# Start-up reordering: derived vector constants moved into `setup_vecs`, the interleaving of the first norm with the raw S5 input product, and half-column weight loads for the first gate tiles

A Trainium2 kernel in Tile, reviewed for correctness before it was run.

## The reference

~~~python
import math
import jax, jax.numpy as jnp
from jax import lax
import numpy as np
D_MODEL = 1024
BATCH = 1
SEQ = 1024
DEPTH = 1
RWKV_WIDTH = D_MODEL // 2
RWKV_HEAD = 64
RWKV_HEADS = RWKV_WIDTH // RWKV_HEAD
DECAY_RANK = 64
AAA_RANK = 64
GATE_RANK = 128
RWKV_SPLITS = (RWKV_WIDTH, 2 * RWKV_WIDTH, 3 * RWKV_WIDTH,
               3 * RWKV_WIDTH + DECAY_RANK, 3 * RWKV_WIDTH + DECAY_RANK + AAA_RANK)
N_RWKV_COLS = 3 * RWKV_WIDTH + DECAY_RANK + AAA_RANK + GATE_RANK
LNX_EPS = 64e-5
S5_WIDTH = D_MODEL // 2
S5_GROUP = 16
S5_GROUPS = S5_WIDTH // S5_GROUP
S5_STATE = 64
STEP_MIN = 1e-3
STEP_MAX = 1e-1
N_IN_COLS = N_RWKV_COLS + S5_WIDTH + 2 * D_MODEL
D_FF = 256 * ((8 * D_MODEL // 3 + 255) // 256)
CONV_WIDTH = 3
NORM_EPS = 1e-6
kernel_name = 'hybrid_rwkv7_s5_gated_merge_convffn'
def rms_norm(x, g):
    xf = x.astype(jnp.float32)
    y = xf * lax.rsqrt(jnp.mean(xf * xf, axis=-1, keepdims=True) + NORM_EPS)
    return y.astype(x.dtype) * g
def token_shift(p, mu):
    prev = jnp.pad(p, ((0, 0), (1, 0), (0, 0)))[:, :-1]
    return p + (prev - p) * mu
def wkv7_scan(r, decay, k, v, a_vec, b_vec):
    bsz, _, nh, n = r.shape
    def step(S, inp):
        r_t, w_t, k_t, v_t, a_t, b_t = inp
        sa = jnp.einsum('bhij,bhj->bhi', S, a_t)
        S = (S * w_t[:, :, None, :] + sa[..., None] * b_t[:, :, None, :]
             + v_t[..., None] * k_t[:, :, None, :])
        return S, jnp.einsum('bhij,bhj->bhi', S, r_t)
    xs = tuple(jnp.moveaxis(t, 1, 0) for t in (r, decay, k, v, a_vec, b_vec))
    S0 = jnp.zeros((bsz, nh, n, n), jnp.float32)
    _, ys = lax.scan(step, S0, xs)
    return jnp.moveaxis(ys, 0, 1)
def rwkv7_branch(p, mu, w0, w2, a0, a2, g2, k_k, k_a, r_k, lnx_w, lnx_b):
    dtype = p.dtype
    f32 = jnp.float32
    bsz, L, _ = p.shape
    p = token_shift(p.astype(f32), mu.astype(f32))
    r, k, v, wd, ad, gd = jnp.split(p, RWKV_SPLITS, axis=-1)
    w = -jax.nn.softplus(-(w0 + jnp.tanh(wd) @ w2)) - 0.5
    decay = jnp.exp(-jnp.exp(w))
    a = jax.nn.sigmoid(a0 + ad @ a2)
    g = jax.nn.sigmoid(gd) @ g2
    hs = (bsz, L, RWKV_HEADS, RWKV_HEAD)
    kk = (k * k_k).reshape(hs)
    kk = kk / jnp.maximum(jnp.linalg.norm(kk, axis=-1, keepdims=True), 1e-12)
    k = k * (1.0 + (a - 1.0) * k_a)
    rh, kh, vh = r.reshape(hs), k.reshape(hs), v.reshape(hs)
    ah = a.reshape(hs)
    y = wkv7_scan(rh, decay.reshape(hs), kh, vh, -kk, kk * ah)
    mean = jnp.mean(y, axis=-1, keepdims=True)
    var = jnp.mean(jnp.square(y - mean), axis=-1, keepdims=True)
    y = ((y - mean) * lax.rsqrt(var + LNX_EPS)).reshape(bsz, L, RWKV_WIDTH) * lnx_w + lnx_b
    bonus = jnp.sum(rh * kh * r_k, axis=-1, keepdims=True) * vh
    y = (y + bonus.reshape(bsz, L, RWKV_WIDTH)) * g
    return y.astype(dtype)
def s5_combine(left, right):
    a_i, b_i = left
    a_j, b_j = right
    return a_j * a_i, a_j * b_i + b_j
def s5_branch(u, a_re, a_im, b_re, b_im, c_re, c_im, d, log_step, w_glu, b_glu):
    f32 = jnp.float32
    bsz, L, _ = u.shape
    lam = lax.complex(a_re.astype(f32), a_im.astype(f32))
    dt = jnp.exp(log_step.astype(f32))[:, None]
    a_bar = jnp.exp(lam * dt)
    b_bar = ((a_bar - 1.0) / lam)[..., None] * lax.complex(b_re.astype(f32), b_im.astype(f32))
    c = lax.complex(c_re.astype(f32), c_im.astype(f32))
    ug = u.astype(f32).reshape(bsz, L, S5_GROUPS, S5_GROUP)
    bu = jnp.einsum('gpc,blgc->blgp', b_bar, ug.astype(jnp.complex64))
    a_elems = jnp.broadcast_to(a_bar, (1, L, S5_GROUPS, S5_STATE))
    _, states = lax.associative_scan(s5_combine, (a_elems, bu), axis=1)
    y = jnp.real(jnp.einsum('gcp,blgp->blgc', c, states)) + d.astype(f32).reshape(S5_GROUPS, S5_GROUP) * ug
    y = jax.nn.gelu(y.reshape(bsz, L, S5_WIDTH)).astype(u.dtype)
    return y * jax.nn.sigmoid(y @ w_glu + b_glu)
def conv_ffn(h, w_up, conv_w, conv_b, w_down):
    L = h.shape[1]
    z = h @ w_up
    zp = jnp.pad(z, ((0, 0), (CONV_WIDTH - 1, 0), (0, 0)))
    z = conv_b + sum(conv_w[j] * zp[:, j:j + L] for j in range(CONV_WIDTH))
    gate, val = jnp.split(z, 2, axis=-1)
    return (jax.nn.gelu(gate) * val) @ w_down
def setup_inputs(seed: int = 0) -> dict:
    key = jax.random.key(seed)
    ks = jax.random.split(key, 40)
    f32 = jnp.float32
    Ld, W, G, P, C, F = DEPTH, RWKV_WIDTH, S5_GROUPS, S5_STATE, S5_GROUP, D_FF
    def nrm(k, shape, scale):
        return jax.random.normal(k, shape, f32) * scale
    def gain(k, shape):
        return 1.0 + 0.05 * jax.random.normal(k, shape, f32)
    n = jnp.arange(P, dtype=f32)
    return {
        'x': nrm(ks[0], (BATCH, SEQ, D_MODEL), 1.0),
        'norm_mix_pre': gain(ks[1], (Ld, D_MODEL)),
        'norm_mix_post': gain(ks[2], (Ld, D_MODEL)),
        'norm_ffn_pre': gain(ks[3], (Ld, D_MODEL)),
        'norm_ffn_post': gain(ks[4], (Ld, D_MODEL)),
        'w_in': nrm(ks[5], (Ld, D_MODEL, N_IN_COLS), D_MODEL ** -0.5),
        'b_gate': nrm(ks[6], (Ld, 2 * D_MODEL), 0.02),
        'rwkv_shift_mu': jax.random.uniform(ks[7], (Ld, N_RWKV_COLS), f32, 0.0, 1.0),
        'rwkv_w0': jax.random.uniform(ks[8], (Ld, W), f32, -6.0, -1.0),
        'rwkv_w2': nrm(ks[9], (Ld, DECAY_RANK, W), 0.1 * DECAY_RANK ** -0.5),
        'rwkv_a0': nrm(ks[10], (Ld, W), 0.1),
        'rwkv_a2': nrm(ks[11], (Ld, AAA_RANK, W), 0.1 * AAA_RANK ** -0.5),
        'rwkv_g2': nrm(ks[12], (Ld, GATE_RANK, W), GATE_RANK ** -0.5),
        'rwkv_k_k': 0.85 + 0.05 * jax.random.normal(ks[13], (Ld, W), f32),
        'rwkv_k_a': gain(ks[14], (Ld, W)),
        'rwkv_r_k': nrm(ks[15], (Ld, RWKV_HEADS, RWKV_HEAD), 0.3),
        'rwkv_lnx_w': gain(ks[16], (Ld, W)),
        'rwkv_lnx_b': nrm(ks[17], (Ld, W), 0.02),
        's5_a_re': -0.5 + 0.01 * jax.random.normal(ks[18], (Ld, G, P), f32),
        's5_a_im': math.pi * n + 0.01 * jax.random.normal(ks[19], (Ld, G, P), f32),
        's5_b_re': nrm(ks[20], (Ld, G, P, C), (2 * C) ** -0.5),
        's5_b_im': nrm(ks[21], (Ld, G, P, C), (2 * C) ** -0.5),
        's5_c_re': nrm(ks[22], (Ld, G, C, P), P ** -0.5),
        's5_c_im': nrm(ks[23], (Ld, G, C, P), P ** -0.5),
        's5_d': nrm(ks[24], (Ld, S5_WIDTH), 1.0),
        's5_log_step': jax.random.uniform(ks[25], (Ld, G), f32, math.log(STEP_MIN), math.log(STEP_MAX)),
        's5_w_glu': nrm(ks[26], (Ld, S5_WIDTH, S5_WIDTH), S5_WIDTH ** -0.5),
        's5_b_glu': nrm(ks[27], (Ld, S5_WIDTH), 0.02),
        'w_branch_rwkv': nrm(ks[28], (Ld, W, D_MODEL), W ** -0.5),
        'w_branch_s5': nrm(ks[29], (Ld, S5_WIDTH, D_MODEL), S5_WIDTH ** -0.5),
        'w_out': nrm(ks[30], (Ld, D_MODEL, D_MODEL), D_MODEL ** -0.5),
        'ffn_w_up': nrm(ks[31], (Ld, D_MODEL, 2 * F), D_MODEL ** -0.5),
        'ffn_conv_w': nrm(ks[32], (Ld, CONV_WIDTH, 2 * F), CONV_WIDTH ** -0.5),
        'ffn_conv_b': nrm(ks[33], (Ld, 2 * F), 0.02),
        'ffn_w_down': nrm(ks[34], (Ld, F, D_MODEL), F ** -0.5),
    }
def reference(x, norm_mix_pre, norm_mix_post, norm_ffn_pre, norm_ffn_post, w_in, b_gate,
              rwkv_shift_mu, rwkv_w0, rwkv_w2, rwkv_a0, rwkv_a2, rwkv_g2, rwkv_k_k, rwkv_k_a,
              rwkv_r_k, rwkv_lnx_w, rwkv_lnx_b, s5_a_re, s5_a_im, s5_b_re, s5_b_im, s5_c_re,
              s5_c_im, s5_d, s5_log_step, s5_w_glu, s5_b_glu, w_branch_rwkv, w_branch_s5, w_out,
              ffn_w_up, ffn_conv_w, ffn_conv_b, ffn_w_down):
    for l in range(DEPTH):
        h = rms_norm(x, norm_mix_pre[l])
        proj = h @ w_in[l]
        p_rwkv = proj[..., :N_RWKV_COLS]
        u_s5 = proj[..., N_RWKV_COLS:N_RWKV_COLS + S5_WIDTH]
        gates = jax.nn.sigmoid(proj[..., N_RWKV_COLS + S5_WIDTH:] + b_gate[l])
        g_rwkv, g_s5 = jnp.split(gates, 2, axis=-1)
        o_rwkv = rwkv7_branch(p_rwkv, rwkv_shift_mu[l], rwkv_w0[l], rwkv_w2[l], rwkv_a0[l],
                              rwkv_a2[l], rwkv_g2[l], rwkv_k_k[l], rwkv_k_a[l], rwkv_r_k[l],
                              rwkv_lnx_w[l], rwkv_lnx_b[l]) @ w_branch_rwkv[l]
        o_s5 = s5_branch(u_s5, s5_a_re[l], s5_a_im[l], s5_b_re[l], s5_b_im[l], s5_c_re[l],
                         s5_c_im[l], s5_d[l], s5_log_step[l], s5_w_glu[l], s5_b_glu[l]) @ w_branch_s5[l]
        mixed = (g_rwkv * o_rwkv + g_s5 * o_s5) @ w_out[l]
        x = x + rms_norm(mixed, norm_mix_post[l])
        h = rms_norm(x, norm_ffn_pre[l])
        f = conv_ffn(h, ffn_w_up[l], ffn_conv_w[l], ffn_conv_b[l], ffn_w_down[l])
        x = x + rms_norm(f, norm_ffn_post[l])
    return x
_drawn_inputs = setup_inputs
def setup_inputs(seed=0):
    import zlib
    import numpy as np
    out = dict(_drawn_inputs(seed))
    spreads = {}
    factors = {'b_gate': 8.0,
     'rwkv_w2': 8.0,
     'rwkv_lnx_b': 4.523,
     's5_a_re': 200.0,
     's5_b_glu': 8.0,
     'ffn_conv_b': 3.498,
     's5_a_im': 34.624,
     's5_b_re': 47.568,
     's5_b_im': 47.296,
     's5_c_re': 47.68,
     's5_c_im': 47.44,
     's5_log_step': 37.888}
    for name, (base, spread) in spreads.items():
        noise = np.random.default_rng([zlib.crc32(name.encode()), seed]).standard_normal(out[name].shape)
        drawn = base * np.exp(spread * noise) if base else spread * noise
        out[name] = __import__('jax').numpy.asarray(drawn.astype(out[name].dtype))
    for name, factor in factors.items():
        out[name] = (out[name] * factor).astype(out[name].dtype)
    return out
~~~

## The kernel before

This version passed the check below.

Parts that the change does not touch are left out, as marked.

~~~python
import math
from contextlib import ExitStack
import numpy as np
import concourse.bass as bass
import concourse.tile as tile
from concourse import mybir
F32 = mybir.dt.float32
F32R = mybir.dt.float32r
I32 = mybir.dt.int32
AF = mybir.ActivationFunctionType
ALU = mybir.AluOpType
AX = mybir.AxisListType
PSUM = bass.MemoryType.PSUM
DRAM = bass.MemoryType.DRAM
D = 1024
T = 1024
NK = D // 128
NH = 8
HD = 64
FT = 22
CDEC = math.exp(-0.5)
MAGIC = 1.5 * 2.0 ** 23
TWO_PI = 2.0 * math.pi
HS = (slice(0, 64), slice(64, 128))
SIN_SCALE = 6.2831845
VEC = {}
# ... lines 27 to 33 left out
NVEC = _o
CST = {}
# ... lines 36 to 40 left out
NCST = _o
# ... lines 42 to 60 left out
class Kern:
# ... lines 62 to 72 left out
    def t4(self, shape):
        return self.s5p.tile(list(shape), F32, tag="T4", name=self.nm("t4"), bufs=NT4)
    def t2(self, dt=F32, shape=(128, 512)):
        return self.work.tile(list(shape), dt, tag="T2", name=self.nm("t2"))
    def ev(self, shape=(128, 512)):
        return self.evp.tile(list(shape), F32, tag="ev", name=self.nm("ev"))
    def mmp(self):
        return self.ps.tile([128, 1024], F32, tag="mm", name=self.nm("mm"), bufs=2)
    def gmp(self):
# ... lines 82 to 84 left out
        return self.ps.tile([128, 512], F32, tag="gm", name=self.nm("gm"), bufs=self.ngm)
    def rp(self, shape=(128, 512)):
        return self.ps.tile(list(shape), F32, tag="rp", name=self.nm("rp"), bufs=2)
    def chp(self, par=None):
        tag = "ch" if par is None else f"ch{par}"
        return self.ps.tile([128, 512], F32, tag=tag, name=self.nm("ch"), bufs=2)
    def chk(self, bufs=2):
        return self.psx.tile([128, 1024], F32, tag="chk", name=self.nm("chk"), bufs=bufs)
    def chb(self):
        return self.psx.tile([128, 512], F32, tag="chb", name=self.nm("chb"), bufs=2)
    def vec(self, name, i):
        o, _ = VEC[name]
        return self.vecs[:, o + i:o + i + 1]
    def cst(self, name):
        o, n = CST[name]
        return self.csts[:, o:o + n]
    def rsqrt(self, x, n, tag):
        nc = self.nc
        V = nc.vector
        y = self.small.tile([128, n], F32, tag=tag + "y", name=self.nm("rsy"), bufs=2)
        h = self.small.tile([128, n], F32, tag=tag + "h", name=self.nm("rsh"), bufs=2)
# ... lines 106 to 113 left out
    def load_w(self, *srcs):
        nc = self.nc
        wh, wl = [], []
        with self.tc.high_priority(HPW):
            for src in srcs:
                for o in range(0, src.shape[1], 512):
                    n = min(512, src.shape[1] - o)
                    h = self.wp.tile([128, 512], F32R, tag="wh", name=self.nm("wh"), bufs=NWH)
                    l = self.wp.tile([128, 512], F32R, tag="wl", name=self.nm("wl"), bufs=NWL)
                    f = self.wp.tile([128, 512], F32, tag="wf", name=self.nm("wf"), bufs=NWF)
# ... lines 124 to 155 left out
    def drive(self, lanes):
        lanes = [[prio, gen, 0.0] for prio, gen in lanes]
        while lanes:
            for lane in lanes:
# ... lines 160 to 162 left out
                if ready() if callable(ready) else ready <= self.now:
                    with self.tc.high_priority(prio):
                        r = next(gen, None)
                    if r is None:
# ... lines 167 to 177 left out
    def background(self):
        while self.fill and not self.pause:
            with self.tc.high_priority(self.fill_prio):
                c = next(self.fill[0], None)
            if c is not None:
# ... lines 183 to 196 left out
    def hsplit(self, x, k, hp, half=False, eng=None):
        hi = hp.tile([128, 512], F32R, tag=f"hh{k}", name=self.nm("hh"), bufs=1)
        lo = hp.tile([128, 512], F32R, tag=f"hl{k}", name=self.nm("hl"), bufs=1)
# ... lines 200 to 205 left out
    def tm(self):
        return self.nrt.tile([128, 512], F32, tag="Tm", name=self.nm("tm"), bufs=NTM)
    def tx(self):
        return self.nrm.tile([128, 512], F32, tag="Tx", name=self.nm("tx"), bufs=NTX)
    def square_into(self, acc, x):
        sq = self.tm()
        self.nc.scalar.activation(sq, x, AF.Square)
        if acc is not None:
            self.nc.vector.tensor_tensor(sq, sq, acc, ALU.add)
        return sq
    def rstd(self, ss, eps, scale):
        v = self.small.tile([128, 4], F32, tag="rv", name=self.nm("rv"), bufs=2)
        self.nc.vector.tensor_scalar(v, ss[:, :4], scale, eps, ALU.mult, ALU.add)
        return self.rsqrt(v, 4, "nr")
    def spread(self, bc, y):
        for tb in range(4):
            self.nc.tensor.matmul(bc[:, tb * 128:(tb + 1) * 128], y[:, tb:tb + 1].to_broadcast([128, 128]),
                                  self.cst("ident"), start=tb == 0, stop=True, skip_group_check=True)
    def setup(self):
        nc = self.nc
        self.vecs = self.const.tile([128, NVEC], F32, name="vecs")
        self.csts = self.const.tile([128, NCST], F32, name="csts")
        nc.gpsimd.dma_start(self.csts[:, 0:128], self.a["cst"][:, 0:128])
        o, n = VEC["g_mix_pre"]
        nc.scalar.dma_start(self.vecs[:, o:o + n], self.a["vec"][:, o:o + n])
        for x, y in ((0, o), (o + n, NVEC)):
            if y > x:
                nc.gpsimd.dma_start(self.vecs[:, x:y], self.a["vec"][:, x:y])
        self.ones1 = self.const.tile([128, 1], F32, name="ones1")
        nc.gpsimd.memset(self.ones1, 1.0)
        self.last = self.const.tile([128, 14], F32, name="last")
        self.edge = self.const.tile([128, 4 * FT], F32, name="edge")
        self.hpi = self.const.tile([128, 1], F32, name="hpi")
        nc.gpsimd.memset(self.hpi, math.pi / 2)
        o, n = VEC["mu"]
        self.mu1 = self.const.tile([128, n], F32, name="mu1")
        nc.vector.tensor_scalar(self.mu1, self.vecs[:, o:o + n], -1.0, 1.0, ALU.mult, ALU.add)
        self.hb = {}
        for name in ("b_gate", "w0", "a0", "b_glu"):
            o, n = VEC[name]
            t = self.const.tile([128, n], F32, name="hb_" + name)
            nc.vector.tensor_scalar(t, self.vecs[:, o:o + n], 0.5, None, ALU.mult)
            self.hb[name] = t
        o, n = VEC["k_a"]
        self.ka_h = self.const.tile([128, n], F32, name="ka_h")
        self.ka_1 = self.const.tile([128, n], F32, name="ka_1")
        nc.vector.tensor_scalar(self.ka_h, self.vecs[:, o:o + n], 0.5, None, ALU.mult)
        nc.vector.tensor_scalar(self.ka_1, self.vecs[:, o:o + n], -0.5, 1.0, ALU.mult, ALU.add)
    def s5_setup(self):
        nc, V = self.nc, self.nc.vector
        c = self.s5c
        a = self.a
        self.s5 = s = {}
        with self.tc.tile_pool(reuse_waits="tile", name="s5tmp", bufs=1) as pool:
            def sm(n=32, dt=F32):
                return pool.tile([128, n], dt, name=self.nm("sm"))
            lr, li, ls = sm(), sm(), sm()
            nc.scalar.dma_start(ls, a["s5_ls"])
            nc.scalar.dma_start(lr, a["s5_a"][0])
            nc.scalar.dma_start(li, a["s5_a"][1])
            def behind(op):
                if self.splits:
                    self.tc.add_manual_dep(op.ins, self.splits[-1][1].ins.name, ORDER)
            def ts(x, s1, s2, o0, o1=None, out=None, n=32):
                y = out if out is not None else sm(n)
                if o1 is None:
                    behind(V.tensor_scalar(y, x, s1, None, o0))
                else:
                    behind(V.tensor_scalar(y, x, s1, s2, o0, o1))
                return y
            def tt(x, y, op, n=32):
                z = sm(n)
                behind(V.tensor_tensor(z, x, y, op))
                return z
            def stt(x, sc, y, o0, o1):
                z = sm()
                behind(V.scalar_tensor_tensor(z, x, sc, y, o0, o1))
                return z
            def rnd(x, sc):
# ... lines 285 to 318 left out
            PI_ = 3.1415925
            def sincos(x):
# ... lines 321 to 323 left out
                if self.splits:
                    self.tc.add_manual_dep(op.ins, self.last_wh.ins.name, ORDER)
                op = nc.scalar.activation(ab, x, AF.Abs)
                if self.splits:
                    self.tc.add_manual_dep(op.ins, self.last_wh.ins.name, ORDER)
# ... lines 329 to 343 left out
            s["fh"] = c.tile([128, 32], F32, name="s5fh")
            s["fl"] = c.tile([128, 32], F32, name="s5fl")
# ... lines 346 to 373 left out
            def halves(top, bot, name):
                y = c.tile([128, 32], F32, name=name)
# ... lines 376 to 384 left out
            s["rho"] = c.tile([128, 32], F32, name="s5rho")
            V.tensor_tensor(s["rho"], r4, r4, ALU.mult)
            ar = c.tile([128, 9, 32], F32, name="s5ar")
            ai = c.tile([128, 9, 32], F32, name="s5ai")
# ... lines 389 to 392 left out
            for w in (1, 2, 4):
# ... lines 394 to 396 left out
                t1 = pool.tile([128, w, 32], F32, name=self.nm("pw"))
                t2 = pool.tile([128, w, 32], F32, name=self.nm("pw"))
# ... lines 399 to 401 left out
                t1 = pool.tile([128, w, 32], F32, name=self.nm("pw"))
                t2 = pool.tile([128, w, 32], F32, name=self.nm("pw"))
# ... lines 404 to 407 left out
            q1 = c.tile([128, 9, 32], F32, name="s5q1")
            q2 = c.tile([128, 9, 32], F32, name="s5q2")
# ... lines 410 to 414 left out
            s["d"] = c.tile([16, 32], F32, name="s5d")
            nc.sync.dma_start(s["d"], a["s5_d"])
    def s5_load(self, b):
        g8 = slice(b * 8, b * 8 + 8)
        self.s5w[b] = []
        for n, j in (("s5_b", 0), ("s5_b", 1), ("s5_c", 0), ("s5_c", 1)):
            t = self.s5c.tile([128, 8, 16], F32, tag=f"{n}{j}", name=self.nm(n), bufs=2)
            self.nc.sync.dma_start(t, self.a[n][j, :, g8, :])
            self.s5w[b].append(t)
    def s5_tables(self, b, d):
# ... lines 425 to 431 left out
        def small():
            return self.s5p.tile([128, 8, 16], F32, tag="sml", bufs=6, name=self.nm("sml"))
# ... lines 434 to 448 left out
        ca = self.s5p.tile([128, 8, 9, 16], F32, tag="ca", name=self.nm("ca"), bufs=2)
        ct = self.s5p.tile([128, 8, 9, 16], F32, tag="ct", name=self.nm("ct"))
        cb = self.s5p.tile([128, 8, 9, 16], F32, tag="cb", name=self.nm("cb"), bufs=2)
# ... lines 452 to 457 left out
        ct2 = self.s5p.tile([128, 8, 9, 16], F32, tag="ct", name=self.nm("ct"))
# ... lines 459 to 462 left out
        wT = self.s5p.tile([128, 8, 3, 64], F32, tag="wT", name=self.nm("wT"))
# ... lines 464 to 469 left out
        kpad = self.s5p.tile([16, 8, 15, 16], F32, tag="kpad", name=self.nm("kpad"))
# ... lines 471 to 475 left out
        dg = self.s5p.tile([16, 8, 16], F32, tag="dg", name=self.nm("dg"))
# ... lines 477 to 534 left out
    def rwkv_setup(self):
        nc = self.nc
        self.S = [self.rk.tile([128, 2, 64], F32, name=f"S{g}") for g in range(2)]
        for g in range(2):
            nc.gpsimd.memset(self.S[g], 0.0)
    def tg(self, tag, bufs, shape=(128, 512), dt=F32, pool=None):
        return (pool or self.rk).tile(list(shape), dt, tag=tag, name=self.nm(tag), bufs=bufs)
    def rwkv_tiles(self, d, g, th):
# ... lines 543 to 549 left out
        d["md"] = self.dram.tile([2, 2, 16, 32, 32], F32, tag="md", name=self.nm("md"), bufs=3)
        d["bv"] = self.dram.tile([2, 128, 512], F32, tag="bv", name=self.nm("bv"), bufs=3)
    def rwkv_front(self, d, u):
# ... lines 553 to 574 left out
        sv = self.small.tile([128, 8], F32, tag="sv", name=self.nm("sv"), bufs=2)
# ... lines 576 to 578 left out
        if self.levelled is not None:
            self.tc.add_manual_dep(scan.ins, self.levelled.ins.name, ORDER)
# ... lines 581 to 584 left out
        tk = self.tg("ld", NLD)
        A.activation(tk, ta, AF.Identity, bias=self.ka_1[:, p:p + 1], scale=self.ka_h[:, p:p + 1])
        V.tensor_tensor(tk, tk, k, ALU.mult)
        for h, sl in enumerate(HS):
# ... lines 589 to 652 left out
    def rwkv_inv(self, d):
# ... lines 654 to 667 left out
        xds = self.dram.tile([32, 2, 8, 4, 32], F32, tag="xd", name=self.nm("xd"), bufs=2)
# ... lines 669 to 677 left out
    def rwkv_level(self, d):
        A, V = self.nc.scalar, self.nc.vector
# ... lines 680 to 703 left out
    def rwkv_chain(self, d):
# ... lines 705 to 716 left out
        def keep(pg):
            t = self.small.tile([128, 2, 64], F32, tag="p1", name=self.nm("p1"), bufs=2)
# ... lines 719 to 725 left out
        for c in range(8):
# ... lines 727 to 738 left out
            spt = self.small.tile([128, 2, 64], F32, tag="spt", name=self.nm("spt"), bufs=1)
# ... lines 740 to 759 left out
    def urgent(self, gen):
        while True:
            with self.tc.high_priority(HPN - HP2):
                r = next(gen, None)
            if r is None:
                return
            yield r
    def rwkv_out(self, d):
# ... lines 768 to 782 left out
        mean = self.small.tile([128, 16], F32, tag="lm", name=self.nm("lm"), bufs=2)
# ... lines 784 to 786 left out
        var = self.small.tile([128, 16], F32, tag="lv", name=self.nm("lv"), bufs=2)
# ... lines 788 to 813 left out
    def inproj(self, *jobs, between=None):
        ws = [self.load_w(self.a["w_in"][mt]) for mt, _ in jobs]
        for th in (1, 0) if between else (0, 1):
            for w, (_, use) in zip(ws, jobs):
                ps = self.gmp()
                yield from self.mm3_steps(ps, w, 0, [h[0] for h in self.h[th]], [h[1] for h in self.h[th]])
                use(th, ps)
            if between and th:
                between()
    def load_x(self, th, pool, xs, n):
        for k in range(len(xs), n):
            x = pool.tile([128, 512], F32, name=self.nm("x"), tag="x", bufs=16)
            self.nc.sync.dma_start(x, self.a["x"][k * 128:k * 128 + 128, th * 512:th * 512 + 512])
            xs.append(x)
    def norm(self, th, xs, pool):
        nc, tc = self.nc, self.tc
        if th == 0:
            self.raw += [self.pair(1, k) for k in range(NK)]
        yield
        ss = self.chk()[:, 0:512]
        for k in range(0, NK, 2):
            sq = [pool.tile([128, 512], F32, tag="sq", name=self.nm("sq"), bufs=8) for _ in range(2)]
            for i in range(2):
                x, g = xs[k + i], self.vec("g_mix_pre", k + i)
                if th == 0:
                    hi, lo = self.raw[k + i]
                    nc.scalar.activation(hi, x, AF.Identity, scale=g)
                    nc.vector.scalar_tensor_tensor(lo, x, g, hi.bitcast(F32), ALU.mult, ALU.subtract)
                op = nc.scalar.activation(sq[i], x, AF.Square)
                if th and k == i == 0:
                    tc.add_manual_dep(op.ins, self.splits[4][0].ins.name, ORDER)
            op = nc.vector.tensor_tensor(sq[0], sq[0], sq[1], ALU.add)
            if th and k == 0:
                tc.add_manual_dep(op.ins, self.splits[4][1].ins.name, ORDER)
            self.sumsq(ss, sq[0], k == 0)
            yield
        y = self.rstd(ss, 1e-6, 1.0 / D)
        yield
        bc = self.chk()[:, 0:512]
        self.spread(bc, y)
        if th == 0:
            self.rbc = pool.tile([128, 512], F32, tag="rbc", name=self.nm("rbc"))
            nc.scalar.copy(self.rbc, bc)
            yield
        h = []
        for k in range(NK):
            nc.vector.scalar_tensor_tensor(xs[k], xs[k], self.vec("g_mix_pre", k), bc, ALU.mult, ALU.mult)
            h.append(self.hsplit(xs[k], k, self.hp[th]))
            self.splits.append(self.split_ops)
        self.h[th] = h
    def shifted(self, ps, mt, th):
        V = self.nc.vector
        y = self.ev()
        mu = self.vec("mu", mt)
        self.nc.scalar.activation(y, ps, AF.Identity, scale=self.mu1[:, mt:mt + 1])
        V.scalar_tensor_tensor(y[:, 1:512], ps[:, 0:511], mu, y[:, 1:512], ALU.mult, ALU.add)
        if th == 0:
            V.tensor_copy(self.last[:, mt:mt + 1], ps[:, 511:512])
        else:
            V.scalar_tensor_tensor(y[:, 0:1], self.last[:, mt:mt + 1], mu, y[:, 0:1], ALU.mult, ALU.add)
        return y
    def shifted_into(self, xs, mt):
        nc = self.nc
# ... lines 877 to 886 left out
    def lowrank(self, xs, js):
        nc = self.nc
        for j, hb, dst in js:
            w = self.load_w(self.a["w_lr"][j])
            for th in range(2):
                for p in range(4):
# ... lines 893 to 902 left out
    def rkv(self, p):
        for mt in (4 + p, p, 8 + p):
            def use(th, ps):
                y = self.shifted(ps, mt, th)
                self.nc.gpsimd.dma_start(self.RKV[mt][:, th * 512:th * 512 + 512], y)
            yield from self.inproj((mt, use))
    def mix_in(self):
        def mixed(a, b, n):
            for i, c in enumerate(a):
                yield c
                if i % n == n - 1:
                    c = next(b, None)
                    if c is not None:
                        yield c
            yield from b
        self.load_u8(self.stored)
        xs = [[], []]
        yield from self.inproj((12, self.shifted_into(xs[0], 12)))
        yield from mixed(self.rkv(0), self.lowrank(xs[0], ((0, "w0", self.TZ), (1, "a0", self.TA))), 3)
        yield from self.inproj((13, self.shifted_into(xs[1], 13)))
        yield from mixed(self.rkv(1), self.lowrank(xs[1], ((2, None, self.TG),)), 4)
        self.mixed_in = True
        for p in (2, 3):
            yield from self.rkv(p)
    def gate_tiles(self, *ms, abreast=False):
        def use(m, th, ps):
            t = self.ev()
            self.nc.scalar.activation(t, ps, AF.Tanh, bias=self.hb["b_gate"][:, m:m + 1], scale=0.5)
            self.nc.gpsimd.dma_start(self.GT[m][:, th * 512:th * 512 + 512], t)
        if abreast:
            ws = [self.load_w(self.a["w_in"][18 + m]) for m in ms]
            for th in range(2):
                ps = [self.gmp() for _ in ms]
                xs = [[x[i] for x in self.h[th]] for i in range(2)]
                for _ in zip(*(self.mm3_steps(p, w, 0, *xs) for p, w in zip(ps, ws))):
                    yield 1.36
                for m, p in zip(ms, ps):
                    use(m, th, p)
            return
        yield from self.inproj(*((18 + m, lambda th, ps, m=m: use(m, th, ps)) for m in ms),
                               between=self.merge_values if 15 in ms else None)
    def load_u8(self, b):
        self.nc.sync.dma_start(self.u8[b], self.US[b].rearrange("i c g n -> (i c) g n"))
        self.s5_in_done = b
    def s5_in(self, bs, th, ws, raw=False):
        h = self.raw if raw else self.h[th]
        xh, xl = [x[0] for x in h], [x[1] for x in h]
        ps = [self.gmp() for _ in bs]
        for _ in zip(*(self.mm3_steps(p, w, 0, xh, xl) for p, w in zip(ps, ws))):
            yield 1.36
        for b, p in zip(bs, ps):
            y = self.ev((128, 8, 64))
            t, p = [x.rearrange("p (n j) -> p n j", j=8) for x in (self.rbc, p)]
            if raw:
                self.nc.vector.tensor_tensor(y.rearrange("p i n -> p n i"), p[:, :, ::-1], t[:, :, ::-1], ALU.mult)
            else:
                self.nc.scalar.copy(y.rearrange("p i n -> p n i"), p[:, :, ::-1])
            self.nc.sync.dma_start(self.US[b].rearrange("i c g n -> (c g) i n")[:, :, th * 64:th * 64 + 64], y)
    def s5_ws(self, bs):
        r = [[self.load_w(self.a["w_in"][14 + b][:, o:o + 512]) for b in bs] for o in (0, 512)]
        return [[x + y for x, y in zip(p, q)] for p, q in zip(*r)]
    def start(self, xp):
        tc = self.tc
        def go(gen, n=1):
            for _ in range(n):
                with tc.high_priority(HPN if gen in norms else HPW):
                    next(gen, None)
        with tc.high_priority(HPN):
            self.setup()
            ws, xs = [[None] * 2, [None] * 2], [[], []]
            def half_w(o):
                for i in range(2):
                    with tc.high_priority(HPN - HPW):
                        w = self.load_w(self.a["w_in"][16 + i][:, o:o + 512])
                    ws[0][i] = [a + b for a, b in zip(ws[0][i], w)] if o else w
            half_w(0)
            self.load_x(0, xp, xs[0], 6)
            half_w(512)
            self.load_x(0, xp, xs[0], 8)
            norms = [self.norm(0, xs[0], xp)]
        go(norms[0])
        consts = self.s5_setup()
        with tc.high_priority(HPS):
            next(consts)
        a = self.s5_in((2, 3), 0, ws[0], True)
        for k in range(4):
            go(norms[0])
            go(a, 2)
        with tc.high_priority(HPF - HPW):
            ws[1] = self.s5_ws((0, 1))
        go(norms[0])
        b = self.s5_in((0, 1), 0, ws[1], True)
        with tc.high_priority(HPW):
            self.load_x(1, xp, xs[1], 8)
            norms.append(self.norm(1, xs[1], xp))
        go(norms[1])
        with tc.high_priority(HP):
            self.nc.sync.dma_start(self.csts[:, 128:NCST], self.a["cst"][:, 128:NCST])
            self.s5w = {}
            self.s5_load(0)
            self.s5_load(1)
        go(b, 3)
        go(norms[0])
        with tc.high_priority(HPN - HPW):
            go(a)
        go(norms[0])
        for _ in range(5):
            go(norms[1])
            go(b)
        with tc.high_priority(HPN - HPW):
            go(b)
        g = self.gate_tiles(0, 1, abreast=True)
        go(g, 5)
        go(norms[1], 2)
        go(g, 4)
        self.ws01 = self.s5_ws((0, 1))
        with tc.high_priority(HPS):
            next(consts, None)
        self.started = g
# ... lines 1022 to 1030 left out
    def pair(self, where, k):
        hp = self.hp[where]
        return tuple(hp.tile([128, 512], F32R, tag=f"{n}{k}", name=self.nm(n), bufs=1) for n in ("hh", "hl"))
    def lx(self):
        return self.lxp.tile([128, 512], F32R, tag="lx", name=self.nm("lx"))
    def s5_y(self, t, b, th):
        self.nc.gpsimd.dma_start(t, self.YU[b][th].rearrange("c g j n -> (c g) j n"))
        y = self.nc.scalar.activation(t, t, AF.Gelu_apprx_tanh)
        if self.squared is not None:
            self.tc.add_manual_dep(y.ins, self.squared.ins.name, ORDER)
# ... lines 1041 to 1045 left out
    def glu_tile(self, m, xs, t, y, to, ahead=False):
        nc = self.nc
        w = self.load_w(self.a["w_glu"][m])
        if ahead:
            y = lambda v=y(): v
# ... lines 1051 to 1056 left out
    def gate(self, j, m, th, br, t, out):
        nc = self.nc
        w = self.load_w(self.a["w_br"][j, m])
        (nc.gpsimd if th else nc.sync).dma_start(t, self.GT[8 * j + m][:, th * 512:th * 512 + 512])
        ps = self.gmp()
# ... lines 1062 to 1072 left out
    def merge_values(self):
        if not self.xs0:
            for b in range(4):
                y = self.hp[1].tile([128, 8, 64], F32, tag=f"hh{b}", name=self.nm("y"), bufs=1)
# ... lines 1077 to 1086 left out
    def merge(self, mg):
# ... lines 1088 to 1093 left out
        for i in range(NK + MGAP):
            if i < NK:
                first.append(self.hp[0].tile([128, 512], F32, tag=f"h{'lh'[i // 4]}{i % 4}", name=self.nm("hl"), bufs=1))
# ... lines 1097 to 1104 left out
    def et(self, shape=(128, 512)):
        return self.early.tile(list(shape), F32, tag="et", name=self.nm("et"), bufs=NET)
    def slots(self, n, k):
        return [self.early.tile([128, 512], F32R, tag=f"{n}{2 * k + i}", name=self.nm("e"), bufs=1) for i in range(2)]
# ... lines 1109 to 1128 left out
    def merge_s5(self, first):
# ... lines 1130 to 1132 left out
        for m in range(NK):
# ... lines 1134 to 1138 left out
            first.append(self.early.tile([128, 512], F32, tag=f"ex{m}", name=self.nm("e"), bufs=1))
# ... lines 1140 to 1181 left out
    def outproj_tile(self, th, m, mg, mx):
        w = self.load_w(self.a["w_out"][m])
        ps = self.gmp()
        yield from self.mm3_steps(ps, w, 0, [x[0] for x in mg], [x[1] for x in mg])
        self.outproj_end(th, m, mx, ps)
    def outproj_end(self, th, m, mx, ps):
        nc, hp = self.nc, self.hp[th]
        y = hp.tile([128, 512], F32, tag=f"hl{m}", name=self.nm("mx"), bufs=1)
        nc.scalar.copy(y, ps)
        mx.append(y)
        sq = hp.tile([128, 512], F32, tag=f"hh{m}", name=self.nm("sq"), bufs=1)
# ... lines 1193 to 1196 left out
    def outproj(self, th, mg, mx):
        yield from self.skewed([(self.load_w(self.a["w_out"][m]), lambda ps, m=m: self.outproj_end(th, m, mx, ps))
                                for m in range(2)], mg, range(NK), 2)
        for m in range(2, NK):
            yield from self.outproj_tile(th, m, mg, mx)
    def mid_norms(self, th, mx):
# ... lines 1203 to 1223 left out
        for k in KORD:
            if th:
                y = self.y1[k] = self.y1p.tile([128, 512], F32, tag=f"y1{k}", name=self.nm("y1"), bufs=1)
# ... lines 1227 to 1233 left out
    def prep_t(self):
        V, q = self.nc.vector, self.nc.sync
        def keep(n, j, x):
            hi, lo = [self.topp.tile([128, 512], F32R, tag=f"{c}{n}{j}", name=self.nm("t"), bufs=1) for c in "hl"]
# ... lines 1238 to 1254 left out
    def ahead(self):
        for i in range(NFIRST + 2, FT):
            w = self.load_w(self.a["w_up"][i][:, 512:1024])
            ps = self.gmp()
            yield from self.mm3_steps(ps, w, 0, [h[0] for h in self.h[0][4:8]], [h[1] for h in self.h[0][4:8]])
# ... lines 1260 to 1275 left out
    def up1_steps(self, i, th):
        w = self.load_w(self.a["w_up"][i])
        ps = self.gmp()
        yield from self.mm3_steps(ps, w, 0, [h[0] for h in self.h[th]], [h[1] for h in self.h[th]])
        return self.conv1(ps, i, th)
    def up1_pair(self, i, th):
        y = []
        yield from self.skewed([(self.load_w(self.a["w_up"][j]), lambda ps, j=j: y.append(self.conv1(ps, j, th)))
                                for j in (i, FT + i)], self.h[th], KORD, 2)
        return y
# ... lines 1286 to 1297 left out
    def upt(self, tag, dt=F32, bufs=1):
        return self.up[tag].tile([128, 1024], dt, tag=tag, name=self.nm(tag), bufs=bufs)
    def fast_weights(self, i, a1):
        nc, V, hp = self.nc, self.nc.vector, self.hp[1]
        L, R = slice(0, 512), slice(512, 1024)
# ... lines 1303 to 1318 left out
        s4 = [hp.tile([128, 512], F32R, tag=f"h{c}3", name=self.nm("w"), bufs=1) for c in "hl"]
# ... lines 1320 to 1329 left out
    def fast_up(self, begun):
# ... lines 1331 to 1333 left out
        def keep(n, i, ps):
            t = self.hp[1].tile([128, 512], F32, tag=f"h{'hl'[i % 2]}{n}", name=self.nm("p"), bufs=1)
# ... lines 1336 to 1394 left out
    def down(self, dq0, dqf, dqt, dqa, dqs, dqb):
        nc, V, A = self.nc, self.nc.vector, self.nc.scalar
        mm = nc.tensor.matmul
        HF = FT // 2
        groups = DGROUPS
        ng = len(groups)
        def wide(pool, tag, dt=F32, bufs=1):
            return pool.tile([128, 1024], dt, tag=tag, name=self.nm(tag), bufs=bufs)
        def cache(tag, g):
            n = len(groups[g])
            pool = {"A": dq0 if g < 4 else dqt, "T": dqt, "S": dqa, "B": dqa if g < 3 else dqb}[tag]
            return pool.tile([128, 512 * n], F32, tag=f"{tag}{g}", name=self.nm(tag), bufs=1)
# ... lines 1407 to 1471 left out
        def bank(m):
            return self.ps.tile([128, 512], F32, tag=f"d{m}", name=self.nm("d"), bufs=1)
# ... lines 1474 to 1485 left out
        def ft(tag):
            return dqf.tile([128, 512], F32, tag=tag, name=self.nm(tag), bufs=1)
        def squares(th, x):
            sq = dqa.tile([128, 512], F32, tag="sq", name=self.nm("sq"), bufs=4)
# ... lines 1490 to 1537 left out
        def middle(g):
# ... lines 1539 to 1543 left out
            elif g == 1:
                bc = bank(1)
                self.spread(bc, d["y"])
                d["bc"] = dq0.tile([128, 512], F32, tag="bc", name=self.nm("bc"), bufs=1)
# ... lines 1548 to 1566 left out
    def build(self):
        tc, nc = self.tc, self.nc
        with tc.tile_pool(reuse_waits="tile", name="const", bufs=1) as self.const, tc.tile_pool(reuse_waits="tile", name="small", bufs=1) as self.small, \
                tc.tile_pool(name="dram", bufs=1, space=DRAM) as self.dram:
            def dr(n, shape=(128, T)):
                return self.dram.tile(list(shape), F32, name=n)
# ... lines 1573 to 1585 left out
            with tc.manual_schedule(engines={mybir.EngineType.PE}), \
                    tc.tile_pool(reuse_waits="tile", name="pad", bufs=1, side="right") as pad:
                self.nc.gpsimd.memset(pad.tile([128, 40], F32, name="pad"), 0.0)
                with tc.tile_pool(reuse_waits="tile", name="hp0", bufs=1, side="right") as hp0, \
                        tc.tile_pool(reuse_waits="tile", name="hp1", bufs=1, side="right") as hp1, ExitStack() as tops:
                    self.hp = (hp0, hp1)
                    with ExitStack() as low:
                        self.wp = low.enter_context(tc.tile_pool(reuse_waits="tile", name="wp", bufs=1))
                        self.front_half()
                        self.tail = True
                        self.ps = tops.enter_context(tc.tile_pool(reuse_waits="tile", name="psd", **psum))
                        self.y1p = low.enter_context(tc.tile_pool(reuse_waits="tile", name="y1p", bufs=1))
                        self.nrt = low.enter_context(tc.tile_pool(reuse_waits="tile", name="nrt", bufs=1))
                        self.nrm = low.enter_context(tc.tile_pool(reuse_waits="tile", name="nrm", bufs=1))
                        mx = []
                        with tc.tile_pool(reuse_waits="tile", name="work2", bufs=NT2B) as self.work:
                            self.mix_out(mx)
                        self.early_stack.close()
                        self.topp = tops.enter_context(tc.tile_pool(reuse_waits="tile", name="topp", bufs=1, side="right"))
                        self.work = low.enter_context(tc.tile_pool(reuse_waits="tile", name="work3", bufs=NT2C))
# ... lines 1606 to 1612 left out
                        for i in (NFIRST, NFIRST + 1):
                            wh, wl = self.load_w(self.a["w_up"][i])
                            begun[i] = self.begin(i, {n + 1: ((wh[n], wl[n]), 0) for n in range(2)})
                    with tc.tile_pool(reuse_waits="tile", name="upz", bufs=1) as upz, tc.tile_pool(reuse_waits="tile", name="ups", bufs=1) as ups, \
                            tc.tile_pool(reuse_waits="tile", name="upr", bufs=1) as upr, tc.tile_pool(reuse_waits="tile", name="upy", bufs=1) as upy:
# ... lines 1618 to 1620 left out
                with ExitStack() as st:
                    def pool(n, **k):
                        return st.enter_context(tc.tile_pool(reuse_waits="tile", name=n, bufs=1, **k))
# ... lines 1624 to 1627 left out
    def mix_out(self, mx):
        mg = []
        merge = self.merge_rk(self.first, mg)
        with self.tc.high_priority(HPW):
            next(merge)
        self.fill += [merge, self.outproj(1, mg, mx)]
        self.drive([(HP2, self.mid_norms(0, self.mx0))])
        self.drain()
    def front_half(self):
# ... lines 1637 to 1645 left out
        with tc.tile_pool(reuse_waits="tile", name="lxp", bufs=4) as self.lxp, tc.tile_pool(reuse_waits="tile", name="s5c", bufs=1) as self.s5c, \
                tc.tile_pool(reuse_waits="tile", name="u8p", bufs=1) as u8p, tc.tile_pool(reuse_waits="tile", name="eva", bufs=NEVA) as self.evp, \
                tc.tile_pool(reuse_waits="tile", name="psx", bufs=1, space=PSUM) as self.psx:
            self.ps, self.ngm = self.psx, 4
            self.u8 = [u8p.tile([128, 8, 128], F32, name=f"u8_{b}") for b in range(4)]
            with tc.tile_pool(reuse_waits="tile", name="xp", bufs=1) as xp:
# ... lines 1652 to 1654 left out
            with tc.tile_pool(reuse_waits="tile", name="s5p", bufs=1) as self.s5p:
# ... lines 1656 to 1660 left out
        self.rka = self.early_stack.enter_context(tc.tile_pool(reuse_waits="tile", name="rka", bufs=1, side="right"))
        with tc.tile_pool(reuse_waits="tile", name="rk", bufs=1) as self.rk, tc.tile_pool(reuse_waits="tile", name="evb", bufs=NEV) as self.evp, \
                tc.tile_pool(reuse_waits="tile", name="psy", bufs=1, space=PSUM) as self.psx:
# ... lines 1664 to 1685 left out
    def prep_lane(self, u):
        for i, d in enumerate(self.ds):
# ... lines 1688 to 1692 left out
            if u:
                yield 0, lambda: self.fronts == 2 * i + 2
                with self.tc.high_priority(HPW):
                    self.rwkv_inv(d)
                self.inverse, self.prep = self.now + T_INV, i
# ... lines 1698 to 1704 left out
    def chain_lane(self, mg):
        out = None
        for i, d in enumerate(self.ds):
# ... lines 1708 to 1716 left out
            if i == 3:
                self.early_stack.close()
                self.early = self.early_stack.enter_context(self.tc.tile_pool(reuse_waits="tile", name="early", bufs=1, side="right"))
# ... lines 1720 to 1735 left out
T_LD, T_LT = 14.0, 3.0
NEVA = 4
T_KN, T_BK, T_GR, T_INV, T_LV, T_CH, T_LN, T_LF = 17.0, 13.0, 2.5, 62.0, 1.0, 0.8, 16.0, 14.5
T_X, T_GLU = 3.0, 25.0
T_N0, T_RS, T_N1, T_N2, T_N4, T_N5, T_N3 = 2.5, 4.0, 2.2, 5.0, 1.6, 24.0, 2.0
NET = 5
T_PN = 8.0
KORD = (0, 4, 1, 5, 2, 6, 3, 7)
MGAP = 3
PACE, CREDIT = 0.8, 2.0
NLD = 10
NWH = 4
NWL = 4
NWF = 2
NEV = 3
NFIRST = 1
DGROUPS = ((0, 1), (2, 3), (10,), (4, 5), (6, 7), (8, 9))
OUTORD = ((0, 1, 2, 3, 4, 5, 6, 7), (4, 5, 6, 7, 0, 1, 2, 3))
NT2C = 7
NSET = 3
NSB = 2
NT4 = 8
NG = 12
ADDV = (1, 3, 5, 7)
ACCV = (1, 3, 5, 6, 7)
MIDP = 150
HPW, HPS, HPF, HPN = 400000, 450000, 470000, 500000
ORDER = mybir.DependencyInfo(mybir.DependencyClass.NoSync, mybir.DependencyReason.SCHED_ONLY)
HP, HP2 = 100000, 200000
NT2B = 15
NTX = 6
NTM = 4
_INS = ("x", "w_in", "vec", "cst", "w_lr", "w_glu", "w_br", "w_out", "w_up", "w_down",
        "s5_a", "s5_ls", "s5_b", "s5_c", "s5_d")
def _layout(i):
    i = {k: np.asarray(v) for k, v in i.items()}
    f = {k: v[0] for k, v in i.items()}
    p = np.arange(512).reshape(4, 8, 16).transpose(0, 2, 1).reshape(-1)
    q = np.arange(f["w_in"].shape[1])
    q[14 * 128:18 * 128] = 14 * 128 + p
    f["w_in"] = f["w_in"][:, q]
    f["s5_w_glu"], f["s5_b_glu"] = f["s5_w_glu"][p][:, p], f["s5_b_glu"][p]
    f["w_branch_s5"] = f["w_branch_s5"][p]
# ... lines 1779 to 1791 left out
    return {
        "x": np.ascontiguousarray(f["x"].T), "w_in": tiles(f["w_in"]), "vec": np.ascontiguousarray(vec),
        "cst": _constants(), "w_lr": lr, "w_glu": tiles(f["s5_w_glu"]),
        "w_br": np.stack([tiles(f["w_branch_rwkv"]), tiles(f["w_branch_s5"])]), "w_out": tiles(f["w_out"]),
# ... lines 1796 to 1802 left out
def kernel(**inputs):
# ... lines 1804 to 1808 left out
    for name in _INS:
        a = np.ascontiguousarray(lay[name])
        arrays[f"in_{name}_dram"] = a
        args[name] = nc.dram_tensor(f"in_{name}_dram", a.shape, mybir.dt.from_np(a.dtype), kind="ExternalInput").ap()
    out = nc.dram_tensor("out_0_dram", (D, T), F32, kind="ExternalOutput").ap()
    with tile.TileContext(nc) as tc:
        Kern(tc, args, out).build()
    r = _run(nc, [arrays], core_ids=[0])
    return np.ascontiguousarray(np.asarray(r.results[0]["out_0_dram"]).T).reshape(1, T, D)
~~~

## The change

The change shortens the start of the kernel. The small Vector operations that derive `mu1`, `hb`, `ka_h` and `ka_1` leave `setup` and are queued behind the last square-sum addition of the first norm, so they no longer delay it. The tensor engine's program order at the start is rearranged so that the raw S5 product for tiles 2 and 3 and the norm's sums of squares interleave differently. The first two gate tiles load their weights in interleaved halves through `half_ws`, which is split out of `s5_ws`, so that both products can begin on half a load.

~~~diff
--- before.py
+++ after.py
@@ -236,22 +236,26 @@
         self.last = self.const.tile([128, 14], F32, name="last")
         self.edge = self.const.tile([128, 4 * FT], F32, name="edge")
         self.hpi = self.const.tile([128, 1], F32, name="hpi")
         nc.gpsimd.memset(self.hpi, math.pi / 2)
+    def setup_vecs(self):
+        def behind(op):
+            self.tc.add_manual_dep(op.ins, self.summed.ins.name, ORDER)
+        nc = self.nc
         o, n = VEC["mu"]
         self.mu1 = self.const.tile([128, n], F32, name="mu1")
-        nc.vector.tensor_scalar(self.mu1, self.vecs[:, o:o + n], -1.0, 1.0, ALU.mult, ALU.add)
+        behind(nc.vector.tensor_scalar(self.mu1, self.vecs[:, o:o + n], -1.0, 1.0, ALU.mult, ALU.add))
         self.hb = {}
         for name in ("b_gate", "w0", "a0", "b_glu"):
             o, n = VEC[name]
             t = self.const.tile([128, n], F32, name="hb_" + name)
-            nc.vector.tensor_scalar(t, self.vecs[:, o:o + n], 0.5, None, ALU.mult)
+            behind(nc.vector.tensor_scalar(t, self.vecs[:, o:o + n], 0.5, None, ALU.mult))
             self.hb[name] = t
         o, n = VEC["k_a"]
         self.ka_h = self.const.tile([128, n], F32, name="ka_h")
         self.ka_1 = self.const.tile([128, n], F32, name="ka_1")
-        nc.vector.tensor_scalar(self.ka_h, self.vecs[:, o:o + n], 0.5, None, ALU.mult)
-        nc.vector.tensor_scalar(self.ka_1, self.vecs[:, o:o + n], -0.5, 1.0, ALU.mult, ALU.add)
+        behind(nc.vector.tensor_scalar(self.ka_h, self.vecs[:, o:o + n], 0.5, None, ALU.mult))
+        behind(nc.vector.tensor_scalar(self.ka_1, self.vecs[:, o:o + n], -0.5, 1.0, ALU.mult, ALU.add))
     def s5_setup(self):
         nc, V = self.nc, self.nc.vector
         c = self.s5c
         a = self.a
@@ -842,8 +846,10 @@
                 op = nc.scalar.activation(sq[i], x, AF.Square)
                 if th and k == i == 0:
                     tc.add_manual_dep(op.ins, self.splits[4][0].ins.name, ORDER)
             op = nc.vector.tensor_tensor(sq[0], sq[0], sq[1], ALU.add)
+            if th == 0:
+                self.summed = op
             if th and k == 0:
                 tc.add_manual_dep(op.ins, self.splits[4][1].ins.name, ORDER)
             self.sumsq(ss, sq[0], k == 0)
             yield
@@ -929,9 +935,9 @@
             t = self.ev()
             self.nc.scalar.activation(t, ps, AF.Tanh, bias=self.hb["b_gate"][:, m:m + 1], scale=0.5)
             self.nc.gpsimd.dma_start(self.GT[m][:, th * 512:th * 512 + 512], t)
         if abreast:
-            ws = [self.load_w(self.a["w_in"][18 + m]) for m in ms]
+            ws = self.half_ws([18 + m for m in ms])
             for th in range(2):
                 ps = [self.gmp() for _ in ms]
                 xs = [[x[i] for x in self.h[th]] for i in range(2)]
                 for _ in zip(*(self.mm3_steps(p, w, 0, *xs) for p, w in zip(ps, ws))):
@@ -958,9 +964,11 @@
             else:
                 self.nc.scalar.copy(y.rearrange("p i n -> p n i"), p[:, :, ::-1])
             self.nc.sync.dma_start(self.US[b].rearrange("i c g n -> (c g) i n")[:, :, th * 64:th * 64 + 64], y)
     def s5_ws(self, bs):
-        r = [[self.load_w(self.a["w_in"][14 + b][:, o:o + 512]) for b in bs] for o in (0, 512)]
+        return self.half_ws([14 + b for b in bs])
+    def half_ws(self, ms):
+        r = [[self.load_w(self.a["w_in"][m][:, o:o + 512]) for m in ms] for o in (0, 512)]
         return [[x + y for x, y in zip(p, q)] for p, q in zip(*r)]
     def start(self, xp):
         tc = self.tc
         def go(gen, n=1):
@@ -984,11 +992,15 @@
         consts = self.s5_setup()
         with tc.high_priority(HPS):
             next(consts)
         a = self.s5_in((2, 3), 0, ws[0], True)
-        for k in range(4):
+        go(a, 2)
+        for k in range(3):
+            go(a, 2)
             go(norms[0])
-            go(a, 2)
+        go(norms[0])
+        with tc.high_priority(HPS):
+            self.setup_vecs()
         with tc.high_priority(HPF - HPW):
             ws[1] = self.s5_ws((0, 1))
         go(norms[0])
         b = self.s5_in((0, 1), 0, ws[1], True)
~~~

## The check

The check is the build for the chip, then a run in the instruction-level simulator with its race detector on. The run must end, and the outputs must be finite and agree with the reference within bounds. The ways it can end:

A. it passes
B. a data race: two accesses to the same memory (SBUF, PSUM or DRAM) that nothing orders, a PSUM bank conflict among them
C. a semaphore race: a wait that different increments can meet, or an increment or clear that is not ordered with a wait and can change what the wait sees
D. deadlock or hang: instructions wait on each other for ever, whether the build finds the cycle, the simulator stops, or the run times out
E. NaN or inf turns up in an output or on the way
F. wrong values: finite, but they differ from the reference by more than the check allows
G. a read of memory that was never written or still holds another tile's data, or an access out of bounds
H. the build refuses the kernel: no space, an operand or instruction that the hardware rules do not allow, or a check of the builder such as low-precision accumulation
I. the chip stops the program with an error

## The review, before the run

**Least trusted: the new interleaving in `start`.** The product `a = self.s5_in((2, 3), 0, ws[0], True)` takes its moving operands from `self.raw`. Only `norm` with `th == 0` writes those tiles: `nc.scalar.activation(hi, x, AF.Identity, scale=g)` and the `scalar_tensor_tensor(lo, ...)` after it.

Trips of `norms[0]`:
- The 1st `next` only calls `self.pair(1, k)` eight times and yields. It names tiles and writes nothing.
- The 2nd to 5th each split two chunks (k = 0,1; 2,3; 4,5; 6,7) and issue one `sumsq`.
- The 6th is `rstd`, the 7th writes `rbc`, the 8th writes `h`.

Trips of `a`: the body of `mm3_steps` is not shown, but the counts fix it. `a` gets 8 steps, and a ninth under `HPN - HPW` that must evacuate through `self.rbc`. `b` gets 3 + 5 + 1. There are eight chunks, so one step is one chunk.

Order before the change: N(0,1) a0 a1, N(2,3) a2 a3, N(4,5) a4 a5, N(6,7) a6 a7. Every chunk is split before it is read.

Order after the change:
- `go(a, 2)`: chunks 0,1 are read. Only the first `next` of the norm has run, so nothing is split.
- k=0: `go(a, 2)` reads chunks 2,3, then the norm splits 0,1.
- k=1: `a` reads 4,5, then the norm splits 2,3.
- k=2: `a` reads 6,7, then the norm splits 4,5.
- The last `go(norms[0])` splits 6,7.

All eight steps of `a` come before the split of their own chunk. Tile takes dependencies from the order in which the code issues accesses. The matmuls therefore get no read-after-write edge, and the later splits become write-after-read behind them. Priority cannot repair this: PE is under `manual_schedule`, and a missing edge cannot be recovered.

The tiles are the first users of tags `hh{k}` and `hl{k}` in `hp1`, so no earlier data sits there. A tile gets its slot at its first write, so the read finds either no slot or bytes that were never written. If the build lets it through, the simulator holds NaN there. A build that waits for the slot could instead report a cycle: read waits for slot, slot waits for write, write waits for read.

**Other places checked**
- `self.summed`: set on each `th == 0` trip. All four trips have run when `setup_vecs` is called (1 + 3 + 1 calls, of which four are sum steps). The dependency is an order edge on the Vector queue to an earlier operation. Safe.
- Users of the moved constants: `mu1` in `shifted`, `hb["b_gate"]` in `gate_tiles`, `hb["w0"]` and `hb["a0"]` in `lowrank`, `hb["b_glu"]` in `glu_tile`, `ka_h`/`ka_1` in `rwkv_front`. All are traced later. `norm` uses only `vecs`. Safe.
- The `const` pool is still open, and shapes and dtypes are unchanged. `hpi` stays in `setup`. Safe.
- `half_ws`: two tiles by two halves make four `wh` and four `wl`, equal to `NWH = 4` and `NWL = 4`. The lists join as [first half, second half] per tile, the same result as a full `load_w`. Loading m0a, m1a, m0b, m1b matches the consumption of two products abreast. Safe.
- Trip totals: `norms[0]` still gets 8 calls, `a` 9, `b` 9. `self.rbc` exists before `a` evacuates. Safe.
- PSUM: `ss` lives in a `chk` tile and the products in `gm` tiles, so reordering does not mix accumulation groups in one bank. `gm` has four buffers for two products. Safe.
- DMA into `vecs` and its later Vector reads remain tracked by Tile. No manual semaphore is involved.
- Numerics: the derived constants use the same formulas.

The race detector is unlikely to speak first, since the later writes are ordered behind the reads. NaN in the output is the next stage of the same fault, if nothing refuses the read.

Chances: A 6%, B 2%, C 1%, D 11%, E 6%, F 3%, G 61%, H 9%, I 1%.

Forecast: G.

## The result

The version read memory that it had not written, or went out of bounds.

~~~text
RuntimeError: Attempt to read data for sbuf tensor hh_21_257 (id: 37) accessed memory that's uninitialized
~~~

## The repair

A later version passed the same check. Against the failing version:

~~~diff
--- before.py
+++ after.py
@@ -845,20 +845,23 @@
                     nc.vector.scalar_tensor_tensor(lo, x, g, hi.bitcast(F32), ALU.mult, ALU.subtract)
                 op = nc.scalar.activation(sq[i], x, AF.Square)
                 if th and k == i == 0:
                     tc.add_manual_dep(op.ins, self.splits[4][0].ins.name, ORDER)
             op = nc.vector.tensor_tensor(sq[0], sq[0], sq[1], ALU.add)
             if th == 0:
                 self.summed = op
             if th and k == 0:
                 tc.add_manual_dep(op.ins, self.splits[4][1].ins.name, ORDER)
+            if th == 0:
+                yield
             self.sumsq(ss, sq[0], k == 0)
-            yield
+            if th:
+                yield
         y = self.rstd(ss, 1e-6, 1.0 / D)
         yield
         bc = self.chk()[:, 0:512]
         self.spread(bc, y)
         if th == 0:
             self.rbc = pool.tile([128, 512], F32, tag="rbc", name=self.nm("rbc"))
             nc.scalar.copy(self.rbc, bc)
             yield
         h = []
@@ -987,23 +990,21 @@
             self.load_x(0, xp, xs[0], 6)
             half_w(512)
             self.load_x(0, xp, xs[0], 8)
             norms = [self.norm(0, xs[0], xp)]
         go(norms[0])
         consts = self.s5_setup()
         with tc.high_priority(HPS):
             next(consts)
         a = self.s5_in((2, 3), 0, ws[0], True)
-        go(a, 2)
-        for k in range(3):
+        for k in range(4):
+            go(norms[0])
             go(a, 2)
-            go(norms[0])
-        go(norms[0])
         with tc.high_priority(HPS):
             self.setup_vecs()
         with tc.high_priority(HPF - HPW):
             ws[1] = self.s5_ws((0, 1))
         go(norms[0])
         b = self.s5_in((0, 1), 0, ws[1], True)
         with tc.high_priority(HPW):
             self.load_x(1, xp, xs[1], 8)
             norms.append(self.norm(1, xs[1], xp))
~~~

## Which parts matter

Each of these was run through the same check:

- only the part of the repair at lines 854 to 855 (from `self.sumsq(ss, sq[0], k == 0)`) of the failing version: read memory that it had not written, or went out of bounds, as before
- only the part of the repair at lines 996 to 1000 (from `go(a, 2)`) of the failing version: passed the check

## Why

The fault is the new order of generator steps in `start`:

`go(a, 2)`
`for k in range(3):`
`    go(a, 2)`
`    go(norms[0])`
`go(norms[0])`

Here `a` is `self.s5_in((2, 3), 0, ws[0], True)`. With `raw` true its moving operands are the `hh`/`hl` pairs of `self.raw`. For the first half of the sequence only `norm` with `th == 0` writes them, by `nc.scalar.activation(hi, x, AF.Identity, scale=g)` and the `scalar_tensor_tensor(lo, ...)` beside it.

The first `next` of `norms[0]` runs before `a` exists. It does `self.raw += [self.pair(1, k) for k in range(NK)]` and stops at the bare `yield`, so the tiles are named but nothing is written. The next four calls split two chunks each.

Before the change each loop trip called the norm and then `go(a, 2)`, so a pair of chunks was split before the product read it. After the change the product takes its first two steps before any split. Each of the three trips then runs two more product steps before one norm step. Over its eight steps the product stays at least one pair ahead of the splits. This count takes one step of `mm3_steps` as one chunk. That body is left out, but the nine calls to `a` (eight products and the evacuation) fit it.

Tile derives dependencies from the order in which accesses are traced. A read traced before the first write has no earlier writer, so no wait is created, and PE is under `manual_schedule`. The matmul therefore reads a tile nobody has written, and the simulator reports `sbuf tensor hh_21_257` as `uninitialized`.

The runs of parts decide what cures it. Lines 996 to 1000 alone, which restore `for k in range(4):` with `go(norms[0])` ahead of `go(a, 2)`, passed. This is a true cure: each split is again traced before its read, so the read gets a writer to wait for. No check is relaxed.

The move of the `yield` around `self.sumsq(ss, sq[0], k == 0)` failed alone as before. It leaves the order of splits and product steps in `start` untouched. In the full repair it delays each `sumsq` of the first half to the following norm step, so the product steps for a pair are issued ahead of that pair's `sumsq`. That gives the product priority without moving it ahead of the splits, and has nothing to do with the fault.

`setup_vecs`, `self.summed` and `half_ws` are unchanged in both repaired versions that passed, so they are not the cause.

Not settled: which `k` the tile `hh_21_257` belongs to, since the naming helper is left out, and what one step of `mm3_steps` contains exactly.

## On a chip

Yes. The matmul would have no wait on the split, and the Trainium skill page "Trainium Architecture — The Big Picture" says engines synchronize only through semaphores, so it would multiply whatever bytes lay in SBUF and the S5 input for tiles 2 and 3 would be wrong. This rests on the code and that page; no chip run is shown.

## The review in hindsight

The review was right in both letter and cause. What decided it was advancing both generators call by call: "The 1st `next` only calls `self.pair(1, k)` eight times and yields. It names tiles and writes nothing." Against that, the new `go(a, 2)` had nothing to read, and the listing of the old and new orders showed the product running ahead at every trip.

It then ruled out rescue by scheduling: a read traced before its write gets no edge, and PE is under `manual_schedule`. It rested the step size on call counts because `mm3_steps` is left out, and said so. It kept a build-time cycle over slots open at 11%; the run shows the build let the read through to the simulator. No real flaw shows.

## What to carry to other kernels

When a change reorders calls to generators that share tiles, write out what each `next` issues and check that the write of every tile is traced before its first read. A tile that has been named is not a tile that has been written, and a dependency tracker that follows code order gives no wait to a read placed first. To let one engine do the product before a side reduction, delay the reduction's own step rather than moving the product ahead of the step that produces its operand.
